# A change to a kernel

A Trainium2 kernel in raw Bass. Each change is traced through the code before it is run; then its result is given, and at the end why.

## The inputs

From the reference program:

~~~python
D_MODEL = 1024
BATCH = 1
SEQ = 512
DEPTH = 2
CHUNK = 64
Q_BLOCK = 128
EPS = 1e-6
SSD_HEAD_DIM = 64
SSD_WIDTH = D_MODEL // 2
SSD_HEADS = SSD_WIDTH // SSD_HEAD_DIM
SSD_GROUPS = 2
SSD_STATE = 64
CONV_WIDTH = 4
XBC_WIDTH = SSD_WIDTH + 2 * SSD_GROUPS * SSD_STATE
POOL_WINDOWS = (2, 4, 8, 16)
POOL_GROUPS = len(POOL_WINDOWS)
POOL_WIDTH = D_MODEL // 4
POOL_GROUP_DIM = POOL_WIDTH // POOL_GROUPS
SB_HEAD_DIM = 64
SB_WIDTH = D_MODEL // 4
SB_HEADS = SB_WIDTH // SB_HEAD_DIM
MIX_WIDTH = SSD_WIDTH + POOL_WIDTH + SB_WIDTH
IN_WIDTH = SSD_WIDTH + XBC_WIDTH + SSD_HEADS + POOL_WIDTH + 3 * SB_WIDTH
PEER_HEADS = 8
PEER_TOPK = 16
N_KEYS = 128
N_EXPERTS = N_KEYS * N_KEYS
PEER_QDIM = 256
PEER_HALF = PEER_QDIM // 2
PEER_BLOCK = 128
kernel_name = "hybrid_ssd_pool_stickbreak_peer"
_drawn_inputs = setup_inputs
def setup_inputs(seed: int = 0):
    key = jax.random.key(seed)
    ks = jax.random.split(key, 22)
    L, D = DEPTH, D_MODEL
    f32 = jnp.float32
    nrm = jax.random.normal
    dt0 = jnp.exp(jax.random.uniform(ks[9], (L, SSD_HEADS), f32,
                                     float(np.log(1e-3)), float(np.log(1e-1))))
    return {
        'x': nrm(ks[0], (BATCH, SEQ, D), f32),
        'c': nrm(ks[1], (BATCH, D), f32),
        'ada_w': nrm(ks[2], (L, D, 6 * D), f32) * (0.5 * D ** -0.5),
        'ada_b': nrm(ks[3], (L, 6 * D), f32) * 0.01,
        'mix_norm_g': 1.0 + 0.05 * nrm(ks[4], (L, D), f32),
        'ffn_norm_g': 1.0 + 0.05 * nrm(ks[5], (L, D), f32),
        'w_in': nrm(ks[6], (L, D, IN_WIDTH), f32) * D ** -0.5,
        'conv_w': nrm(ks[7], (L, CONV_WIDTH, XBC_WIDTH), f32) * CONV_WIDTH ** -0.5,
        'conv_b': nrm(ks[8], (L, XBC_WIDTH), f32) * 0.01,
        'dt_bias': dt0 + jnp.log(-jnp.expm1(-dt0)),
        'a_log': jnp.log(jax.random.uniform(ks[10], (L, SSD_HEADS), f32, 1.0, 16.0)),
        'd_skip': 1.0 + 0.05 * nrm(ks[11], (L, SSD_HEADS), f32),
        'ssd_norm_g': 1.0 + 0.05 * nrm(ks[12], (L, SSD_WIDTH), f32),
        'pool_w': nrm(ks[13], (L, POOL_GROUPS, POOL_GROUP_DIM, POOL_GROUP_DIM), f32) * POOL_GROUP_DIM ** -0.5,
        'pool_scale': 1.0 + 0.1 * nrm(ks[14], (L, POOL_WIDTH), f32),
        'w_out': nrm(ks[15], (L, MIX_WIDTH, D), f32) * MIX_WIDTH ** -0.5,
        'peer_wq': nrm(ks[16], (L, D, PEER_HEADS * PEER_QDIM), f32) * D ** -0.5,
        'peer_keys': nrm(ks[17], (L, PEER_HEADS, 2, N_KEYS, PEER_HALF), f32) * PEER_HALF ** -0.5,
        'peer_u': nrm(ks[18], (L, N_EXPERTS, D), f32) * D ** -0.5,
        'peer_v': nrm(ks[19], (L, N_EXPERTS, D), f32),
        'final_norm_g': 1.0 + 0.05 * nrm(ks[20], (D,), f32),
    }
def setup_inputs(seed=0):
    import zlib
    import numpy as np
    out = dict(_drawn_inputs(seed))
    spreads = {}
    factors = {'conv_b': 3.489}
    for name, (base, spread) in spreads.items():
        noise = np.random.default_rng([zlib.crc32(name.encode()), seed]).standard_normal(out[name].shape)
        drawn = base * np.exp(spread * noise) if base else spread * noise
        out[name] = jnp.asarray(drawn.astype(out[name].dtype))
    for name, factor in factors.items():
        out[name] = (out[name] * factor).astype(out[name].dtype)
    return out
~~~

## The kernel

This version passes the check below. Parts that the changes do not touch are left out, as marked.

~~~python
from contextlib import ExitStack
import concourse.bass as bass
from concourse import mybir
F32 = mybir.dt.float32
F32R = mybir.dt.float32r
U32 = mybir.dt.uint32
ALU = mybir.AluOpType
ACT = mybir.ActivationFunctionType
AX = mybir.AxisListType
P = 128
LAYERS = 2
D = 1024
KT = D // P
T = 512
NT = T // P
EPS = 1e-6
HEADS = 8
# ... lines 18 to 20 left out
N_IN = 18
DT_TILE = 8
LOOSE = XP0
N_OUT = KT
N_Q = 16
N_KEYS = 128
OUT0 = N_IN
WQ0 = OUT0 + N_OUT
U0 = WQ0 + N_Q
EV0 = U0 + N_KEYS
STREAM = EV0 + N_KEYS
TAKEN = EV0
assert EV0 % 2 == 0 and U0 % 2 == 0 and WQ0 % 2 == 0 and OUT0 % 2 == 0
PAD = 16
PJW = PAD + T
# ... lines 36 to 46 left out
TG = P
TD = T - TG
# ... lines 49 to 61 left out
def quads_of(n):
# ... lines 63 to 65 left out
    first = i // 2 * 3 + i % 2
# ... lines 67 to 86 left out
RHS_PARTS = 2 * KT + 1
HI_PARTS = 2 * KT + 2
class Steps:
    def __init__(self, eng, sem, settled=None):
        self.eng, self.sem, self.settled, self.n = eng, sem, settled, 0
    def settle(self):
        self.eng.sem_inc(self.settled, 1)
    def link(self, ins):
        ins.then_inc(self.sem, 1)
        self.n += 1
        self.eng.wait_ge(self.sem, self.n)
def build(nc, xT, cT, final_g, adaw, wst, params, keysT, u_0, u_1, v_0, v_1, g_dram, a_dram, outT):
    u_rows, v_rows = (u_0, u_1), (v_0, v_1)
    ctx = ExitStack()
    with ctx:
        def sb(name, shape, dt=F32, where=ctx):
            return where.enter_context(nc.sbuf_tensor(name, shape, dt))
        def sem(name):
            return ctx.enter_context(nc.semaphore(name))
# ... lines 106 to 109 left out
        ones = sb("ones", [P, P])
# ... lines 111 to 114 left out
        fin_g = sb("fin_g", [P, KT])
        par = sb("par", [P, NPAR])
        mod = sb("mod", [P, 6, KT])
        mod_raw = sb("mod_raw", [P, 6 * KT])
        gs = sb("gs", [P, 2, KT])
        hH = sb("hH", [P, KT, T], F32R)
        hL = sb("hL", [P, KT, T], F32R)
        w_raw = sb("w_raw", [P, RAWS, D])
# ... lines 123 to 128 stand in the diff
        mixer = ExitStack()
        pj = sb("pj", [P, N_IN, PJW], where=mixer)
        h32 = sb("h32", [P, KT, T], where=mixer)
        nrm = sb("nrm", [P, 4, T], where=mixer)
# ... lines 133 to 136 left out
        xbc = sb("xbc", [P, 6, T], where=scan)
# ... lines 138 to 163 left out
        mixed = h32
# ... lines 165 to 185 left out
        sc2 = sb("sc2", [P, NT, N_KEYS], where=r2)
# ... lines 187 to 198 left out
        stage = [sb(f"stage{s}", [P, N_KEYS, GCHUNK], where=r3) for s in range(2)]
        sb("r3_idx", [P, 20256 - 18432], where=r3)
        oneh += [sb(f"oneh{s}", [P, 2, QUAD, P], where=r3) for s in range(2, OH_SLOTS)]
        r3.close()
# ... lines 203 to 213 stand in the diff
        ada_buf = sb("ada_buf", [P, ADA_SLOTS, ADA_COLS], where=late)
        ada_row = sb("ada_row", [P, T], where=late)
        late.close()
        bank = [ctx.enter_context(nc.psum_tensor(f"bank{i}", [P, T], F32)) for i in range(8)]
        s_const = sem("const_ready")
        s_in = sem("inputs_in")
        s_cond = sem("cond_ready")
        s_gate = sem("layer_may_start")
# ... lines 222 to 229 left out
        s_raw = [sem(f"w_raw_in{s}") for s in range(RAWS)]
        s_wh = sem("w_hi_ready")
        s_wl = sem("w_lo_ready")
# ... lines 233 to 241 stand in the diff
        s_rhs = sem("rhs_ready")
        s_dve = sem("dve_steps")
        s_act = sem("act_steps")
# ... lines 245 to 268 left out
        s_st = sem("state_ready")
        s_yt = sem("y_transposed")
# ... lines 271 to 279 stand in the diff
        s_vt = sem("v_tokens_done")
        s_vtv = sem("v_tokens_ready")
# ... lines 282 to 317 left out
        s_fin = sem("result_ready")
        s_ret = sem("result_stored")
        block = ctx.enter_context(nc.Block())
        @block.sync
        def _(sp):
            sp.dma_start(x[:, :, :], xT).then_inc(s_in, 16)
            sp.dma_start(cond[:, :], cT).then_inc(s_in, 16)
            sp.dma_start(fin_g[:, :], final_g).then_inc(s_in, 16)
            def load_w(l, n):
                g = l * STREAM + n
                if g >= RAWS:
                    sp.wait_ge(s_wh, g - RAWS + 1)
                    sp.wait_ge(s_wl, g - RAWS + 1)
                sp.dma_start(w_raw[:, g % RAWS, :], wst[l, n]).then_inc(s_raw[g % RAWS], 16)
            def store_act(l, p):
                sp.wait_ge(s_taken, l * TAKEN + p * 2 + (U0 + 4))
                sp.dma_start(a_dram[p], act_out[:, p % 2, :, :]).then_inc(s_ast[p % 2], 16)
            def load_group(l, g):
                s = g % 2
                if g >= 2:
                    sp.wait_ge(s_cp, l * N_KEYS + (g - 1) * GROUP)
                for q in range(2):
                    sp.wait_ge(s_ast[q], (l * GROUPS + g + 1) * 16)
# ... lines 341 to 345 left out
            for l in range(LAYERS):
                if l == 0:
                    sp.wait_ge(s_gate, 1)
                    sp.dma_start(par[:, :], params[0]).then_inc(s_par, 16)
                for n in range(STREAM):
                    if l > 0 and n == RAWS:
                        sp.wait_ge(s_gate, l + 1)
                        sp.dma_start(par[:, :], params[l]).then_inc(s_par, 16)
                    if n == OUT0 + 5:
                        sp.wait_ge(s_rhs, l * RHS_PARTS + KT + 1)
                        sp.dma_start(keys[:, :, :], keysT[l]).then_inc(s_keys, 16)
                    if n == U0 + 126:
                        for s in range(2):
                            sp.wait_ge(s_gst[s], (l + 1) * (GCHUNKS // 2) * 16)
# ... lines 360 to 362 left out
                    if EV0 + 6 <= n < STREAM - 2 and (n - EV0 + 2) % GROUP == 0:
                        load_group(l, (n - EV0 + 2) // GROUP)
# ... lines 365 to 373 stand in the diff
            pool.memset(ident[:, :], 0.0).then_inc(s_const, 1)
            pool.memset(tri_le[:, :], 1.0).then_inc(s_const, 1)
            pool.memset(tri_ge[:, :], 1.0).then_inc(s_const, 1)
            pool.memset(tri_lt[:, :], 1.0).then_inc(s_const, 1)
            pool.iota(iota[:, :], pattern=[[1, P]], base=0, channel_multiplier=0,
                      allow_small_or_imprecise_dtypes=True).then_inc(s_const, 1)
            pool.iota(inv_count[:, :, :], pattern=[[0, 2], [1, T]], base=1, channel_multiplier=0,
                      allow_small_or_imprecise_dtypes=True).then_inc(s_const, 1)
            pool.wait_ge(s_const, 7)
            pool.affine_select(out=ident[:, :], in_=ident[:, :], compare_op=ALU.not_equal, fill=1.0,
                               base=0, pattern=[[-1, P]], channel_multiplier=1).then_inc(s_const, 1)
            pool.affine_select(out=tri_le[:, :], in_=tri_le[:, :], compare_op=ALU.is_ge, fill=0.0,
                               base=0, pattern=[[1, P]], channel_multiplier=-1).then_inc(s_const, 1)
            pool.affine_select(out=tri_ge[:, :], in_=tri_ge[:, :], compare_op=ALU.is_ge, fill=0.0,
                               base=0, pattern=[[-1, P]], channel_multiplier=1).then_inc(s_const, 1)
            pool.affine_select(out=tri_lt[:, :], in_=tri_lt[:, :], compare_op=ALU.is_gt, fill=0.0,
                               base=0, pattern=[[1, P]], channel_multiplier=-1).then_inc(s_const, 1)
# ... lines 391 to 397 left out
            pool.wait_ge(s_rhs, KT + 1)
# ... lines 399 to 401 left out
            for l in range(LAYERS):
# ... lines 403 to 412 left out
        @block.scalar
        def _(act):
# ... lines 415 to 432 stand in the diff
                    nc.scalar.activation(hH[:, k, :], h32[:, k, :], ACT.Identity,
                                         bias=mod[:, 3 * which, k:k + 1]).then_inc(s_hh, 1)
            def ada_rows(at, i):
                n = at * ADA_SETS + i
                act.wait_ge(s_adat, n * KT + KT)
                if n >= 1:
                    act.wait_ge(s_adam, n)
                nc.scalar.activation(ada_row[:, :], bank[ADA_BANK[at][i]][:, :], ACT.Copy).then_inc(s_arow, 1)
# ... lines 441 to 454 stand in the diff
                    nc.scalar.activation(pj[:, n, PAD:PJW], bank[n % 2][:, :],
                                         ACT.Silu if Z0 <= n < Z0 + 4 else ACT.Copy).then_inc(s_taken, 1)
                    if LOOSE < n <= LOOSE + 6:
                        j = n - LOOSE - 1
                        act.wait_ge(s_conv, l * 6 + j + 1)
                        nc.scalar.activation(xbc[:, j, :], xbc[:, j, :], ACT.Silu).then_inc(s_xbc, 1)
                    if l == 0 and n == KT + 1:
                        ada_rows(0, 1)
                    if n == DT_TILE + 1:
                        act.wait_ge(s_dt1, l + 1)
                        nc.scalar.activation(tiny[:, 3, :], tiny[:, 2, :], ACT.Exp)
                        nc.scalar.activation(tiny[:, 4, 0:HEADS], pcol("a_log"), ACT.Exp).then_inc(s_dt2, 1)
                        act.wait_ge(s_dt3, l + 1)
                        nc.scalar.activation(tiny[:, 6, :], tiny[:, 5, :], ACT.Ln).then_inc(s_dt4, 1)
# ... lines 469 to 471 left out
                nc.scalar.activation(tiny[:, 9, :], tiny[:, 8, :], ACT.Exp)
                nc.scalar.activation(tiny[:, 11, :], tiny[:, 10, :], ACT.Exp)
                nc.scalar.activation(tiny[:, 13, :], tiny[:, 12, :], ACT.Exp).then_inc(s_dec, 1)
                for tt in range(NT):
                    for g in range(2):
                        act.wait_ge(s_seg, l * 8 + tt * 2 + g + 1)
                        nc.scalar.activation(seg[:, g, :], seg[:, g, :], ACT.Exp).then_inc(s_exp, 1)
                def att_logs(h):
# ... lines 480 to 482 left out
                    steps.link(nc.scalar.activation(ez[:, :], zs[h % 2][:, :], ACT.Abs))
                    steps.link(nc.scalar.activation(ez[:, :], ez[:, :], ACT.Exp, scale=-1.0))
                    nc.scalar.activation(ez[:, :], ez[:, :], ACT.Ln, bias=ones[:, 0:1]).then_inc(s_lg, 1)
# ... lines 486 to 493 stand in the diff
                for h in range(SB_HEADS):
                    act.wait_ge(s_arg, l * 4 + h + 1)
                    nc.scalar.activation(arg[h % 2][:, :], arg[h % 2][:, :], ACT.Exp).then_inc(s_w, 1)
                    if h + 2 < SB_HEADS:
                        att_logs(h + 2)
# ... lines 499 to 515 stand in the diff
                    hi(l, WQ0 + n + 2)
                    act.wait_ge(s_sc, l * N_Q + n + 1)
                    nc.scalar.activation(qT[:, s, :], bank[s][:, :], ACT.Copy).then_inc(s_taken, 1)
# ... lines 519 to 522 left out
                for n in range(N_KEYS):
                    for q in quads_of(n):
                        act.wait_ge(s_oh, l * QUADS + q + 1)
                        for t in range(QUAD):
                            oh = oneh[q % OH_SLOTS][:, 1, t, :]
                            ins = nc.scalar.activation(oh, oh, ACT.Copy, scale=idxT[:, 2, q * QUAD + t:q * QUAD + t + 1])
                        ins.then_inc(s_gh, 1)
                    hi(l, U0 + n + 2)
# ... lines 531 to 533 left out
                    nc.scalar.activation(act_out[:, p % 2, n % 2, :], bank[n % 2][:, 0:TD], ACT.Gelu).then_inc(s_taken, 1)
                    if n == 1:
                        act.wait_ge(s_htr, l + 1)
                        for h in range(2):
                            nc.scalar.activation(htok[:, h * T:(h + 1) * T], bank[6 + h][:, :], ACT.Copy).then_inc(s_htv, 1)
                    tt, m = n // PICK_TILES, n % PICK_TILES
                    if tt < NT and m == 6:
                        act.wait_ge(s_shift, l * NT + tt + 1)
                        nc.scalar.activation(bestv[:, :, :], bestv[:, :, :], ACT.Exp).then_inc(s_gexp, 1)
                    if 2 <= tt <= NT and m == 1:
                        act.wait_ge(s_rtt, l * (NT - 1) + tt - 1)
                        nc.scalar.activation(idxT[:, :, (tt - 2) * P:(tt - 1) * P],
                                             bank[2][:, 0:3 * P].rearrange("p (a b) -> p a b", a=3),
                                             ACT.Copy).then_inc(s_idx, 1)
                    for q in quads_of(n):
# ... lines 549 to 552 left out
                        nc.scalar.activation(
                            stage[c % 2][:, :, i * QUAD:(i + 1) * QUAD].rearrange("p e t -> p t e"),
                            bank[2 + q % 2][:, :].rearrange("p (t e) -> p t e", t=QUAD),
                            ACT.Copy).then_inc(s_gv, 1)
# ... lines 557 to 560 left out
                    if n >= N_KEYS - 2:
                        b = n - (N_KEYS - 2)
                        act.wait_ge(s_cp, l * N_KEYS + b + 1)
                        nc.scalar.activation(c_hi[:, b, :], coef[:, b, :], ACT.Copy).then_inc(s_chi, 1)
                act.wait_ge(s_gd, l * GATHERS + UG)
                nc.scalar.activation(gcoef[:, :], gact[:, :], ACT.Gelu).then_inc(s_ga, 1)
                for b in range(N_KEYS):
# ... lines 568 to 601 stand in the diff
            pe.sem_inc(s_gv, 2)
            pe.wait_ge(s_const, 11)
            pe.wait_ge(s_cond, 1)
            for l in range(LAYERS):
                def ada_chunk(at, c):
                    n = at * ADA_CHUNKS + c
                    i, k = c // KT, c % KT
                    pe.wait_ge(s_ada[n % ADA_SLOTS], (n // ADA_SLOTS + 1) * 16)
                    for j in range(ADA_GROUPS):
                        last = mm(bank[ADA_BANK[at][i]][32 * j:32 * j + 32, :],
                                  tiny[:, 0, k:k + 1].broadcast_to([P, 32]),
                                  ada_buf[:, n % ADA_SLOTS, j * T:(j + 1) * T], start=(k == 0), stop=(k == KT - 1))
                    last.then_inc(s_adat, 1)
                def modulation(at, i, b):
                    pe.wait_ge(s_arow, at * ADA_SETS + i + 1)
                    out = bank[b][:, i * 2 * KT:(i + 1) * 2 * KT].rearrange("p (j m) -> p m j", m=T // P)
# ... lines 618 to 634 stand in the diff
                pe.wait_ge(s_h32, l + 1)
                w_dt = pcol("w_dt").rearrange("p (k h) -> p k h", k=KT)
                for tt in range(NT):
                    for k in range(KT):
                        last = mm(bank[4][:, tt * HEADS:(tt + 1) * HEADS], h32[:, k, tt * P:(tt + 1) * P],
                                  w_dt[:, k, :], start=(k == 0), stop=(k == KT - 1))
                last.then_inc(s_dtm, 1)
                for n in range(DT_TILE, N_IN):
                    project(l, n, n % 2)
                    if l == 0:
                        if n <= 2 * KT:
                            ada_chunk(0, KT + n - 1)
                        if n == DT_TILE + 2:
                            modulation(0, 1, 5)
                if l == 0:
                    modulation(0, 2, 5)
                pe.wait_ge(s_dta, l + 1)
                mm(bank[5][:, 64:96], tri_le[:, :], tiny[:, 7, :], start=True, stop=True)
                mm(bank[5][:, 96:128], ones[:, :], tiny[:, 7, :], start=True, stop=True).then_inc(s_acs, 1)
# ... lines 654 to 670 left out
                pe.wait_ge(s_taken, l * TAKEN + N_IN + 2)
# ... lines 672 to 764 left out
                for g in range(2):
                    for k in range(2):
                        last = mm(bank[g][:, :], ones[:, :], y_tok[:, 2 * g + k, :], start=(k == 0), stop=(k == 1))
                    last.then_inc(s_yss, 1)
# ... lines 769 to 776 left out
                pe.wait_ge(s_rhs, l * RHS_PARTS + KT + 1)
                steps.settle()
                for n in range(N_OUT):
# ... lines 780 to 786 stand in the diff
                    pe.wait_ge(s_scv, l * N_Q + n + 1)
                    for tt in range(NT):
# ... lines 789 to 797 stand in the diff
                        if n == 1:
                            modulation(1, 0, 4)
                if l == 0:
                    ada_chunk(1, ADA_CHUNKS - 1)
                scores(N_Q - 1, 1)
                if l == 0:
                    modulation(1, 1, 4)
                def u_tile(n, s):
                    project(l, U0 + n, s, tokens=slice(TG, T))
# ... lines 807 to 848 left out
                def v_block(b, j, first=False, final=False):
                    pe.wait_ge(s_wh, l * STREAM + b + (EV0 + 1))
                    pe.wait_ge(s_wl, l * STREAM + b + (EV0 + 1))
                    pe.wait_ge(s_coef, l * N_KEYS + b + 1)
                    for k in range(KT):
                        for w, c in ((w_hi, c_hi), (w_hi, c_lo), (w_lo, c_hi)):
                            last = mm(bank[k][:, TG:T], w[j % 2][:, k, :], c[:, j, :],
                                      start=(first and w is w_hi and c is c_hi), stop=(final and w is w_lo))
# ... lines 857 to 862 left out
                    last.then_inc(s_tile, 1)
                pe.wait_ge(s_taken, l * TAKEN + TAKEN + 2)
# ... lines 865 to 867 left out
                for j in range(GROUP):
                    v_block(j, j, first=(j == 0))
                with pe.Fori(1, GROUPS - 1) as g:
                    for j in range(GROUP):
# ... lines 872 to 878 stand in the diff
            link = steps.link
            v = nc.vector
            def lo(l, n):
                g = l * STREAM + n
                if g == LAYERS * STREAM or g == LAYERS * STREAM + 1:
                    return
                if g >= 2:
                    dve.wait_ge(s_tile, g - 1)
                dve.wait_ge(s_wh, g + 1)
# ... lines 888 to 912 stand in the diff
            ins.then_inc(s_const, 1)
            dve.wait_ge(s_const, 12)
# ... lines 915 to 920 stand in the diff
                    lo(0, 0)
# ... lines 922 to 934 stand in the diff
                    ins = v.tensor_scalar(h32[:, k, :], h32[:, k, :], mod[:, 0, k:k + 1], None, ALU.add)
                ins.then_inc(s_h32, 1)
                q = lambda n: tiny[:, n, :]
                def conv(j):
                    dve.wait_ge(s_taken, l * TAKEN + (XS0 + j + 3))
                    src = lambda w: pj[:, XS0 + j, PAD - 3 + w:PJW - 3 + w]
                    link(v.tensor_scalar(xbc[:, j, :], src(0), cw[:, j, 0:1], pcol("conv_b")[:, j:j + 1],
                                         ALU.mult, ALU.add))
                    for w in (1, 2):
                        link(v.scalar_tensor_tensor(xbc[:, j, :], src(w), cw[:, j, w:w + 1], xbc[:, j, :],
                                                    ALU.mult, ALU.add))
                    v.scalar_tensor_tensor(xbc[:, j, :], src(3), cw[:, j, 3:4], xbc[:, j, :],
                                           ALU.mult, ALU.add).then_inc(s_conv, 1)
                def time_step():
                    dve.wait_ge(s_dtm, l + 1)
                    bias = pcol("dt_bias").unsqueeze(1).broadcast_to([P, NT, HEADS])
# ... lines 951 to 954 left out
                    v.tensor_scalar(q(5), q(3), 1.0, None, ALU.add).then_inc(s_dt3, 1)
# ... lines 956 to 970 left out
                for n in range(N_IN):
# ... lines 972 to 976 left out
                    if n == LOOSE + 6:
                        dve.wait_ge(s_taken, l * TAKEN + (XP0 + 1 + 3))
                        link(v.tensor_tensor(pool_a[:, :, 1:], xp[:, :, 1:], xp[:, :, :PJW - 1], ALU.add))
                        link(v.tensor_tensor(pool_b[:, :, 3:], pool_a[:, :, 3:], pool_a[:, :, 1:PJW - 2], ALU.add))
                    if n == LOOSE + 7:
                        for p0, j, src in ((0, 0, pool_a), (64, 0, pool_b)):
                            v.tensor_tensor(pooled[p0:p0 + 64, j, :], src[p0:p0 + 64, j, PAD:], inv_count[p0:p0 + 64, j, :], ALU.mult)
                        link(v.tensor_tensor(pool_c[:, 1, 7:], pool_b[:, 1, 7:], pool_b[:, 1, 3:PJW - 4], ALU.add))
                    if n == LOOSE + 8:
                        link(v.tensor_tensor(pool_a[:, 1, 15:], pool_c[:, 1, 15:], pool_c[:, 1, 7:PJW - 8], ALU.add))
                        for p0, j, src in ((0, 1, pool_c), (64, 1, pool_a)):
                            ins = v.tensor_tensor(pooled[p0:p0 + 64, j, :], src[p0:p0 + 64, j, PAD:], inv_count[p0:p0 + 64, j, :], ALU.mult)
# ... lines 989 to 993 left out
                    dve.wait_ge(s_adam, ADA_SETS)
                sums = bank[5] if l == 0 else mod_raw
# ... lines 996 to 1001 stand in the diff
                dve.wait_ge(s_pm, l + 1)
                for j in range(2):
                    ins = v.tensor_scalar(mixed[:, 4 + j, :], bank[6 + j][:, :], pcol("pool_scale")[:, j:j + 1], None, ALU.mult)
                ins.then_inc(s_pmv, 1)
                def by_head(n, tt):
                    return tiny[:, n, tt * HEADS:(tt + 1) * HEADS].unsqueeze(2).broadcast_to([P, HEADS, HD])
# ... lines 1008 to 1026 left out
                for tt in range(NT):
                    for g in range(2):
# ... lines 1029 to 1031 left out
                        sums = tiny[:, 8, tt * HEADS + 4 * g:tt * HEADS + 4 * g + 4].unsqueeze(2).broadcast_to([P, 4, P])
# ... lines 1033 to 1063 left out
                    else:
# ... lines 1065 to 1068 left out
                        v.tensor_tensor(y_tok[:, tt, :], y_tok[:, tt, :], bank[3][:, :], ALU.add).then_inc(s_yv, 1)
                dve.wait_ge(s_taken, l * TAKEN + N_IN + 2)
                for j in range(4):
                    dve.wait_ge(s_yt, l * 4 + j + 1)
                    link(v.scalar_tensor_tensor(xbc[:, j, :], xbc[:, j, :], pcol("d_skip")[:, j:j + 1],
                                                bank[2 + j][:, :], ALU.mult, ALU.add))
                    v.tensor_tensor(xbc[:, j, :], xbc[:, j, :], pj[:, Z0 + j, PAD:PJW], ALU.mult).then_inc(s_ygv, 1)
# ... lines 1076 to 1080 left out
                def att_keep(h):
                    dve.wait_ge(s_lg, l * 4 + h + 1)
                    lk = nlk[h % 2]
                    link(v.scalar_tensor_tensor(lk[:, :], zs[h % 2][:, :], 0.0, ez[:, :], ALU.max, ALU.add))
# ... lines 1085 to 1087 left out
                def att_taken(h):
                    r = slice(64 * (h % 2), 64 * (h % 2) + 64)
                    dve.wait_ge(s_ay, l * 4 + h + 1)
                    v.tensor_copy(mixed[r, 6 + h // 2, :], bank[h % 2][r, :]).then_inc(s_ayv, 1)
# ... lines 1092 to 1100 stand in the diff
                        att_scaled(1)
                        att_keep(0)
                    else:
                        ins.then_inc(s_ymix, 1)
                dve.wait_ge(s_ymix, l + 1)
                att_keep(1)
                for h in range(SB_HEADS):
# ... lines 1108 to 1123 left out
                    if h == 0:
                        dve.wait_ge(s_hh, l * HI_PARTS + (KT + 1))
                        v.tensor_tensor(hL[:, 0:6, :], mixed[:, 0:6, :], hH[:, 0:6, :].bitcast(F32), ALU.subtract)
                    if h >= 1:
                        att_taken(h - 1)
                att_taken(SB_HEADS - 1)
                dve.wait_ge(s_hh, l * HI_PARTS + (KT + 2))
# ... lines 1131 to 1141 stand in the diff
                                ALU.add).then_inc(s_hsh, 1)
                each = lambda f: [f(tt) for tt in range(NT)][-1]
                def best_keys(n, s):
                    sc = lambda tt: bank[2 + s][:, tt * P:(tt + 1) * P]
                    dve.wait_ge(s_sc, l * N_Q + n + 3)
                    steps.settle()
                    link(each(lambda tt: v.max(v16[:, s, tt, 0:8], sc(tt))))
                    steps.settle()
# ... lines 1150 to 1153 left out
                    steps.settle()
                    link(each(lambda tt: v.max(v16[:, s, tt, 8:16], sc2[:, tt, :])))
                    steps.settle()
# ... lines 1157 to 1165 left out
                def gather_u(k):
                    n = l * GATHERS + k
                    dve.wait_ge(s_g[n % RING], (n // RING + 1) * 16)
                    v.tensor_tensor_reduce(ring[:, n % RING, :], ring[:, n % RING, :], htok[:, :], 1.0, 0.0,
                                           ALU.mult, ALU.add, gact[:, k:k + 1]).then_inc(s_gd, 1)
# ... lines 1171 to 1188 left out
                for tt in range(NT):
# ... lines 1190 to 1235 left out
                    if tt == 0:
                        v.scalar_tensor_tensor(gidx[:, :], route[:, 0, :], float(N_KEYS), route[:, 1, :],
                                               ALU.mult, ALU.add).then_inc(s_gidx, 1)
# ... lines 1239 to 1252 left out
                def coef_low(b):
                    dve.wait_ge(s_chi, l * N_KEYS + b + 1)
# ... lines 1255 to 1258 left out
                for n in range(NT * PICK_TILES, N_KEYS):
# ... lines 1260 to 1266 left out
                    if n >= N_KEYS - 2:
                        coefs(n - (N_KEYS - 2))
                    lo(l, U0 + n + 2)
                    if n >= N_KEYS - 2:
                        coef_low(n - (N_KEYS - 2))
                    if l == 0 and n == NT * PICK_TILES:
                        dve.wait_ge(s_adam, 2 * ADA_SETS)
                        v.tensor_copy(mod_raw[:, :], bank[4][:, 0:6 * KT]).then_inc(s_modr, 1)
                assert k == UG
                k = 0
                for b in range(N_KEYS):
                    if b + 2 < N_KEYS:
# ... lines 1279 to 1281 left out
                        link(v.tensor_tensor(gcoef[:, :], gcoef[:, :], ggate[:, :], ALU.mult))
                    for _ in range(V_GATHERS[b]):
                        gather_v(k)
# ... lines 1285 to 1291 stand in the diff
                    if k < KT - 1:
# ... lines 1293 to 1306 stand in the diff
    from concourse.bass_utils import run_bass_kernel_spmd
    a = {k: np.asarray(v) for k, v in inputs.items()}
    L = LAYERS
# ... lines 1310 to 1319 left out
    u = a["peer_u"].reshape(L, N_KEYS, N_KEYS, KT, P).transpose(0, 2, 4, 3, 1)
    ev = a["peer_v"].reshape(L, N_KEYS, N_KEYS, D).transpose(0, 2, 1, 3).reshape(L, N_KEYS, P, KT, P)
# ... lines 1322 to 1350 left out
    out = nc.dram_tensor("outT", (P, KT, T), F32, kind="ExternalOutput").ap()
# ... lines 1352 to 1355 left out
~~~

## The check

Each version is built for the chip and then run in the instruction-level simulator with its race detector on. The run must end, and the outputs must be finite and agree with the reference within bounds. A version can fail by a data race, a semaphore race, a deadlock, NaN or inf, wrong values, a read of memory that it has not written, or a refusal by the build. The simulator fills memory that was never written with NaN and refuses most reads of bytes that still belong to an earlier tile. The race detector takes semaphore waits and drains, with what follows from them, as order. Queue order serves between TensorE's matmuls and transposes, except in the row-tile case below; on another engine it does not order a compute instruction's write after an earlier compute instruction's read, whatever the distance. It also counts as data races, when nothing orders them, two engines on one PSUM bank and 32-partition quadrant, reads included; two matmuls from different row tiles of one tiling mode into one bank and quadrant; and two Pool instructions in which different Q7 cores both read or both write the same 16 partitions, the cores being counted from each operand's start partition. A wait on an engine's compute instruction covers its earlier compute instructions. Most reads of SBUF or PSUM bytes last written under another tensor's name are refused, padding included.

## Change 1, to the kernel above

~~~diff
--- before.py
+++ after.py
@@ -123,6 +123,7 @@
         w_hi = [sb(f"w_hi{s}", [P, KT, P], F32R) for s in range(2)]
         w_lo = [sb(f"w_lo{s}", [P, KT, P], F32R) for s in range(2)]
         tiny = sb("tiny", [P, 16, 32])
+        ssd_g = tiny[:, 0, 16:20]
         def pcol(name, n=None):
             a, w = PCOL[name]
             return par[:, a:a + w]
@@ -203,11 +204,11 @@
         ex = ExitStack()
         gates = [sb(f"gates{s}", [P, GCHUNKS, GROUP, GCHUNK], where=ex) for s in range(2)]
         act_in = [sb(f"act_in{s}", [P, 2, 2, TD], where=ex) for s in range(2)]
-        coef = sb("coef", [P, 2, TD], where=ex)
         c_hi = sb("c_hi", [P, GROUP, TD], F32R, where=ex)
         c_lo = sb("c_lo", [P, GROUP, TD], F32R, where=ex)
-        sb("ex_pad", [P, 13312 - 9984], where=ex)
+        sb("ex_to_nrm", [P, 13600 - 9216], where=ex)
         vacc = sb("vacc", [P, D], where=ex)
+        coef = sb("coef", [P, 2, TD], where=ex)
         ex.close()
         late = ExitStack()
         sb("late_pad", [P, 22912], where=late)
@@ -233,9 +234,10 @@
         s_tile = sem("tile_done")
         s_taken = sem("tile_taken")
         s_sq = sem("squares_ready")
+        s_gsum = sem("square_group_sums_done")
+        s_part = sem("square_group_sums_taken")
         s_ssum = sem("square_sum_done")
-        s_var = sem("variance_ready")
-        s_root = sem("root_ready")
+        s_x = sem("x_updated")
         s_nrm = sem("normed_ready")
         s_h32 = sem("modulated_ready")
         s_hh = sem("rhs_hi_ready")
@@ -271,9 +273,7 @@
         s_ygv = sem("y_gated")
         s_ysq = sem("y_squares_ready")
         s_yss = sem("y_square_sum_done")
-        s_yvar = sem("y_variance_ready")
         s_ymix = sem("y_and_pool_mixed_ready")
-        s_yroot = sem("y_root_ready")
         s_pool = sem("pooled_ready")
         s_pm = sem("pool_mixed_done")
         s_pmv = sem("pool_mixed_taken")
@@ -365,9 +365,10 @@
                     load_w(l, n)
                     if U0 + 6 <= n < EV0 + 6 and n % 2 == 0:
                         store_act(l, (n - U0 - 6) // 2)
-            sp.wait_ge(s_fin, 1)
-            sp.dma_start(outT, x[:, :, :]).then_inc(s_ret, 16)
-            sp.wait_ge(s_ret, 16)
+            for k in range(KT):
+                sp.wait_ge(s_fin, k + 1)
+                sp.dma_start(outT[:, k, :], x[:, k, :]).then_inc(s_ret, 16)
+            sp.wait_ge(s_ret, KT * 16)
         @block.gpsimd
         def _(pool):
             pool.memset(ones[:, :], 1.0).then_inc(s_const, 1)
@@ -415,18 +416,18 @@
             steps = Steps(act, s_act)
             def hi(l, n):
                 g = l * STREAM + n
-                if g == LAYERS * STREAM or g == LAYERS * STREAM + 1:
+                if g == LAYERS * STREAM:
                     return
                 act.wait_ge(s_raw[g % RAWS], (g // RAWS + 1) * 16)
                 if g >= 2:
                     act.wait_ge(s_tile, g - 1)
                 nc.scalar.activation(w_hi[g % 2][:, :, :].rearrange("p a b -> p (a b)"), w_raw[:, g % RAWS, :],
                                      ACT.Copy).then_inc(s_wh, 1)
-            def norm_squares(k0, k1):
-                nc.scalar.activation(h32[:, k0:k1, :], x[:, k0:k1, :], ACT.Square).then_inc(s_sq, 1)
-            def root(sem_in, val, src, dst, sem_out):
-                act.wait_ge(sem_in, val)
-                nc.scalar.activation(dst, src, ACT.Sqrt).then_inc(sem_out, 1)
+            def norm_square(k):
+                nc.scalar.activation(h32[:, k, :], x[:, k, :], ACT.Square).then_inc(s_sq, 1)
+            def norm_part(m):
+                act.wait_ge(s_gsum, m + 1)
+                nc.scalar.activation(nrm[:, 1, :], bank[2][:, :], ACT.Copy, scale=1.0 / 32).then_inc(s_part, 1)
             def normed_hi(l, which):
                 for k in range(KT):
                     act.wait_ge(s_nrm, l * 2 * KT + (which * KT + k + 1))
@@ -441,14 +442,18 @@
             act.wait_ge(s_in, 48)
             nc.scalar.activation(tiny[:, 0, 0:KT], cond[:, :], ACT.Silu).then_inc(s_cond, 1)
             for l in range(LAYERS):
-                act.wait_ge(s_gate, l + 1)
-                for k in range(0, KT, 2):
-                    norm_squares(k, k + 2)
+                if l == 0:
+                    act.wait_ge(s_gate, 1)
+                for k in range(KT):
+                    if l > 0:
+                        act.wait_ge(s_x, (l - 1) * KT + k + 1)
+                    norm_square(k)
                 if l == 0:
                     hi(0, 0)
-                    hi(0, 1)
+                hi(l, 1)
+                norm_part(2 * l)
+                if l == 0:
                     ada_rows(0, 0)
-                root(s_var, l * 2 + 1, nrm[:, 0, :], nrm[:, 1, :], s_root)
                 normed_hi(l, 0)
                 for n in range(N_IN):
                     hi(l, n + 2)
@@ -486,8 +491,6 @@
                 act.wait_ge(s_ygv, l * 4 + 4)
                 nc.scalar.activation(y_tok[:, :, :], xbc[:, 0:4, :], ACT.Square).then_inc(s_ysq, 1)
                 att_logs(0)
-                root(s_yvar, l * 2 + 1, nrm[:, 0, :], nrm[:, 1, :], s_yroot)
-                root(s_yvar, l * 2 + 2, nrm[:, 0, :], nrm[:, 1, :], s_yroot)
                 att_logs(1)
                 act.wait_ge(s_ymix, l + 1)
                 nc.scalar.activation(hH[:, 0:6, :], mixed[:, 0:6, :], ACT.Copy).then_inc(s_hh, 1)
@@ -499,17 +502,18 @@
                 act.wait_ge(s_ayv, l * 4 + 4)
                 nc.scalar.activation(hH[:, 6:8, :], mixed[:, 6:8, :], ACT.Copy).then_inc(s_hh, 1)
                 for n in range(N_OUT):
-                    hi(l, OUT0 + n + 2)
-                    if n % 2 == 1:
+                    if n >= 1:
                         act.wait_ge(s_rhs, l * RHS_PARTS + KT + 1)
-                        if n >= 3:
-                            act.wait_ge(s_taken, l * TAKEN + (OUT0 + n - 2 + 3))
-                            norm_squares(n - 3, n - 1)
+                        act.wait_ge(s_taken, l * TAKEN + OUT0 + n + 2)
+                        norm_square(n - 1)
+                    if n < N_OUT - 1:
+                        hi(l, OUT0 + n + 2)
                 act.wait_ge(s_taken, l * TAKEN + WQ0 + 2)
-                norm_squares(N_OUT - 2, N_OUT)
+                norm_square(KT - 1)
+                hi(l, WQ0 + 1)
+                norm_part(2 * l + 1)
                 if l == 0:
                     ada_rows(1, 0)
-                root(s_var, l * 2 + 2, nrm[:, 0, :], nrm[:, 1, :], s_root)
                 normed_hi(l, 1)
                 for n in range(N_Q):
                     s = n % 2
@@ -568,34 +572,50 @@
                     if b + 2 < N_KEYS:
                         act.wait_ge(s_cp, l * N_KEYS + b + 3)
                         nc.scalar.activation(c_hi[:, (b + 2) % GROUP, :], coef[:, b % 2, :], ACT.Copy).then_inc(s_chi, 1)
-                    hi(l, EV0 + b + 2)
-            act.wait_ge(s_gate, LAYERS + 1)
-            for k in range(0, KT, 2):
-                norm_squares(k, k + 2)
-            root(s_var, LAYERS * 2 + 1, nrm[:, 0, :], nrm[:, 1, :], s_root)
+                    if b < N_KEYS - 1:
+                        hi(l, EV0 + b + 2)
+            for k in range(KT):
+                act.wait_ge(s_x, (LAYERS - 1) * KT + k + 1)
+                norm_square(k)
+            norm_part(2 * LAYERS)
         @block.tensor
         def _(pe):
             mm = nc.tensor.matmul
             steps = Steps(pe, None, s_pset)
-            def project(l, n, s, rhs=None, tokens=None):
+            def project(l, n, s, tokens=None):
                 t = slice(0, T) if tokens is None else tokens
                 pe.wait_ge(s_wh, l * STREAM + n + 1)
                 pe.wait_ge(s_wl, l * STREAM + n + 1)
                 pe.wait_ge(s_taken, l * TAKEN + n + 1)
                 for k in range(KT):
-                    if rhs is not None:
-                        pe.wait_ge(s_rhs, rhs + k + 1)
                     for a, b in ((w_hi, hH), (w_hi, hL), (w_lo, hH)):
                         last = mm(bank[s][:, 0:t.stop - t.start], a[s][:, k, :], b[:, k, t],
                                   start=(k == 0 and a is w_hi and b is hH),
                                   stop=(k == KT - 1 and a is w_lo))
                 last.then_inc(s_tile, 1)
-            def norm_sum(first):
+            def project_pair(l, n, rhs):
+                pe.wait_ge(s_wh, l * STREAM + n + 2)
+                pe.wait_ge(s_wl, l * STREAM + n + 2)
+                pe.wait_ge(s_taken, l * TAKEN + n + 2)
                 for k in range(KT):
-                    if k % 2 == 0:
-                        pe.wait_ge(s_sq, first + k // 2 + 1)
-                    last = mm(bank[2][:, :], ones[:, :], h32[:, k, :], start=(k == 0), stop=(k == KT - 1))
-                last.then_inc(s_ssum, 1)
+                    pe.wait_ge(s_rhs, rhs + k + 1)
+                    for s in range(2):
+                        for a, b in ((w_hi, hH), (w_hi, hL), (w_lo, hH)):
+                            last = mm(bank[s][:, :], a[s][:, k, :], b[:, k, :],
+                                      start=(k == 0 and a is w_hi and b is hH),
+                                      stop=(k == KT - 1 and a is w_lo))
+                        if k == KT - 1:
+                            last.then_inc(s_tile, 1)
+            def norm_groups(m, k0):
+                pe.wait_ge(s_sq, m * KT + k0 + 4)
+                for j in range(4):
+                    last = mm(bank[2][32 * j:32 * j + 32, :], ones[:, 0:32], h32[:, k0 + j, :],
+                              start=(k0 == 0), stop=(k0 > 0))
+                if k0 > 0:
+                    last.then_inc(s_gsum, 1)
+            def norm_total(m):
+                pe.wait_ge(s_part, m + 1)
+                mm(bank[3][:, :], ones[:, :], nrm[:, 1, :], start=True, stop=True).then_inc(s_ssum, 1)
             pe.sem_inc(s_taken, 2)
             pe.sem_inc(s_scv, 2)
             pe.sem_inc(s_sc, 2)
@@ -618,17 +638,21 @@
                     for m in range(T // P):
                         ins = mm(out[:, m, :], ada_row[:, m * P:(m + 1) * P], ident[:, 0:P:P // ADA_GROUPS], start=True, stop=True)
                     ins.then_inc(s_adam, 1)
-                pe.wait_ge(s_gate, l + 1)
                 if l == 0:
                     for c in range(KT // 2):
                         ada_chunk(0, c)
-                norm_sum(l * KT)
+                norm_groups(2 * l, 0)
+                norm_groups(2 * l, 4)
                 if l == 0:
                     for c in range(KT // 2, KT):
                         ada_chunk(0, c)
-                    modulation(0, 0, 3)
-                project(l, 0, 0, rhs=l * RHS_PARTS)
-                for n in range(1, DT_TILE):
+                norm_total(2 * l)
+                if l == 0:
+                    modulation(0, 0, 4)
+                project_pair(l, 0, l * RHS_PARTS)
+                if l == 0:
+                    ada_chunk(0, KT)
+                for n in range(2, DT_TILE):
                     project(l, n, n % 2)
                     if l == 0:
                         ada_chunk(0, KT + n - 1)
@@ -780,7 +804,10 @@
                     project(l, OUT0 + n, n % 2)
                     if l == 0:
                         ada_chunk(1, n)
-                norm_sum(l * KT + KT // 2)
+                    if n == N_OUT - 3:
+                        norm_groups(2 * l + 1, 0)
+                norm_groups(2 * l + 1, 4)
+                norm_total(2 * l + 1)
                 pe.wait_ge(s_keys, (l + 1) * 16)
                 def scores(n, s):
                     pe.wait_ge(s_taken, l * TAKEN + n + (WQ0 + 3))
@@ -789,9 +816,10 @@
                         last = mm(bank[2 + s][:, tt * P:(tt + 1) * P], qT[:, s, tt * P:(tt + 1) * P],
                                   keys[:, n, :], start=True, stop=True)
                     last.then_inc(s_sc, 1)
-                project(l, WQ0, 0, rhs=l * RHS_PARTS + KT + 1)
+                project_pair(l, WQ0, l * RHS_PARTS + KT + 1)
                 for n in range(N_Q - 1):
-                    project(l, WQ0 + n + 1, (n + 1) % 2)
+                    if n >= 1:
+                        project(l, WQ0 + n + 1, (n + 1) % 2)
                     scores(n, n % 2)
                     if l == 0:
                         ada_chunk(1, KT + n)
@@ -872,7 +900,9 @@
                         v_block(g * GROUP + j, j)
                 for j in range(GROUP):
                     v_block(N_KEYS - GROUP + j, j, final=(j == GROUP - 1))
-            norm_sum(LAYERS * KT)
+            norm_groups(2 * LAYERS, 0)
+            norm_groups(2 * LAYERS, 4)
+            norm_total(2 * LAYERS)
         @block.vector
         def _(dve):
             steps = Steps(dve, s_dve, s_dset)
@@ -888,25 +918,26 @@
                 v.tensor_tensor(w_lo[g % 2][:, :, :].rearrange("p a b -> p (a b)"), w_raw[:, g % RAWS, :],
                                 w_hi[g % 2][:, :, :].rearrange("p a b -> p (a b)").bitcast(F32),
                                 ALU.subtract).then_inc(s_wl, 1)
-            def inv_root(psum, count, sem_var, sem_root, root_val):
-                v.tensor_scalar(nrm[:, 0, :], psum, 1.0 / count, EPS, ALU.mult, ALU.add).then_inc(sem_var, 1)
-                dve.wait_ge(sem_root, root_val)
-                link(v.reciprocal(nrm[:, 2, :], nrm[:, 1, :]))
-                link(v.tensor_tensor(nrm[:, 3, :], nrm[:, 2, :], nrm[:, 2, :], ALU.mult))
-                link(v.tensor_tensor(nrm[:, 3, :], nrm[:, 3, :], nrm[:, 0, :], ALU.mult))
-                link(v.tensor_scalar(nrm[:, 3, :], nrm[:, 3, :], -0.5, 1.5, ALU.mult, ALU.add))
-                link(v.tensor_tensor(nrm[:, 2, :], nrm[:, 2, :], nrm[:, 3, :], ALU.mult))
-            def normed(l, which):
-                dve.wait_ge(s_ssum, l * 2 + which + 1)
-                inv_root(bank[2][:, :], D, s_var, s_root, l * 2 + which + 1)
+            def inv_root(psum, count):
+                link(v.tensor_scalar(nrm[:, 2, :], psum, count * EPS, -0.5, ALU.add, ALU.mult))
+                link(v.scalar_tensor_tensor(nrm[:, 3, :], nrm[:, 2, :], -0.5, nrm[:, 2, :], ALU.mult, ALU.mult))
+                link(v.scalar_tensor_tensor(nrm[:, 3, :], psum, count * EPS, nrm[:, 3, :], ALU.add, ALU.mult))
+                link(v.scalar_tensor_tensor(nrm[:, 2, :], nrm[:, 3, :], 1.5, nrm[:, 2, :], ALU.add, ALU.mult))
+            def normed(m):
+                dve.wait_ge(s_ssum, m + 1)
+                inv_root(bank[3][:, :], D)
             def modulated(l, which):
-                for k in range(KT):
+                def scaled(k):
                     v.scalar_tensor_tensor(h32[:, k, :], x[:, k, :], gs[:, which, k:k + 1], nrm[:, 2, :],
                                            ALU.mult, ALU.mult).then_inc(s_nrm, 1)
+                scaled(0)
+                scaled(1)
                 for k in range(KT):
                     dve.wait_ge(s_hh, l * HI_PARTS + (which * (KT + 2) + k + 1))
                     v.scalar_tensor_tensor(hL[:, k, :], h32[:, k, :], mod[:, 3 * which, k:k + 1],
                                            hH[:, k, :].bitcast(F32), ALU.add, ALU.subtract).then_inc(s_rhs, 1)
+                    if k + 2 < KT:
+                        scaled(k + 2)
             dve.wait_ge(s_const, 11)
             for j, p0, w in ((0, 0, 2), (0, 64, 4), (1, 0, 8), (1, 64, 16)):
                 ins = v.tensor_scalar(inv_count[p0:p0 + 64, j, :], inv_count[p0:p0 + 64, j, :], float(w), None, ALU.min)
@@ -915,6 +946,7 @@
             v.reciprocal(inv_count[:, :, :], inv_count[:, :, :]).then_inc(s_const, 1)
             dve.wait_ge(s_const, 13)
             dve.wait_ge(s_in, 48)
+            v.tensor_scalar(fin_g[:, :], fin_g[:, :], float(D) ** 0.5, None, ALU.mult)
             v.memset(tiny[:, 15, 0:1], 0.0).then_inc(s_gate, 1)
             for l in range(LAYERS):
                 if l == 0:
@@ -922,13 +954,15 @@
                     lo(0, 1)
                 dve.wait_ge(s_par, (l + 1) * 16)
                 v.memset(pj[:, :, 0:PAD], 0.0)
-                normed(l, 0)
+                v.tensor_scalar(ssd_g, pcol("ssd_g"), (2.0 * P) ** 0.5, None, ALU.mult)
                 if l == 0:
                     dve.wait_ge(s_adam, 1)
                 m1 = mod[:, 0:2, :].rearrange("p a b -> p (a b)")
-                sums = bank[3] if l == 0 else mod_raw
+                sums = bank[4] if l == 0 else mod_raw
                 link(v.tensor_tensor(m1, sums[:, 0:2 * KT], pcol("ada_b")[:, 0:2 * KT], ALU.add))
                 link(v.scalar_tensor_tensor(gs[:, 0, :], mod[:, 1, :], 1.0, pcol("g_mix"), ALU.add, ALU.mult))
+                link(v.tensor_scalar(gs[:, 0, :], gs[:, 0, :], float(D) ** 0.5, None, ALU.mult))
+                normed(2 * l)
                 modulated(l, 0)
                 dve.wait_ge(s_rhs, l * RHS_PARTS + KT)
                 for k in range(KT):
@@ -996,6 +1030,7 @@
                 m2 = mod[:, 2:6, :].rearrange("p a b -> p (a b)")
                 link(v.tensor_tensor(m2, sums[:, 2 * KT:6 * KT], pcol("ada_b")[:, 2 * KT:6 * KT], ALU.add))
                 link(v.scalar_tensor_tensor(gs[:, 1, :], mod[:, 4, :], 1.0, pcol("g_ffn"), ALU.add, ALU.mult))
+                link(v.tensor_scalar(gs[:, 1, :], gs[:, 1, :], float(D) ** 0.5, None, ALU.mult))
                 link(v.tensor_copy(q(8), bank[5][:, 64:96]))
                 v.tensor_copy(q(12), bank[5][:, 96:128])
                 v.tensor_tensor(q(10), bank[5][:, 96:128], q(8), ALU.subtract).then_inc(s_acv, 1)
@@ -1092,9 +1127,9 @@
                 att_scaled(0)
                 for g in range(2):
                     dve.wait_ge(s_yss, l * 2 + g + 1)
-                    inv_root(bank[g][:, :], 2 * P, s_yvar, s_yroot, l * 2 + g + 1)
+                    inv_root(bank[g][:, :], 2 * P)
                     for j in (2 * g, 2 * g + 1):
-                        ins = v.scalar_tensor_tensor(mixed[:, j, :], xbc[:, j, :], pcol("ssd_g")[:, j:j + 1],
+                        ins = v.scalar_tensor_tensor(mixed[:, j, :], xbc[:, j, :], ssd_g[:, j:j + 1],
                                                      nrm[:, 2, :], ALU.mult, ALU.mult)
                     if g == 0:
                         link(ins)
@@ -1131,11 +1166,13 @@
                 v.tensor_tensor(hL[:, 6:8, :], mixed[:, 6:8, :], hH[:, 6:8, :].bitcast(F32),
                                 ALU.subtract).then_inc(s_rhs, 1)
                 for k in range(N_OUT):
-                    lo(l, OUT0 + k + 2)
+                    if k < N_OUT - 1:
+                        lo(l, OUT0 + k + 2)
                     dve.wait_ge(s_tile, l * STREAM + OUT0 + k + 1)
                     v.scalar_tensor_tensor(x[:, k, :], bank[k % 2][:, :], mod[:, 2, k:k + 1], x[:, k, :],
                                            ALU.mult, ALU.add).then_inc(s_taken, 1)
-                normed(l, 1)
+                lo(l, WQ0 + 1)
+                normed(2 * l + 1)
                 modulated(l, 1)
                 dve.wait_ge(s_rhs, l * RHS_PARTS + RHS_PARTS)
                 v.tensor_tensor(h32[:, :, 0:TG], h32[:, :, 0:TG], mod[:, 3, :].unsqueeze(2).broadcast_to([P, KT, TG]),
@@ -1285,7 +1322,7 @@
                         k += 1
                     if b + 2 < N_KEYS:
                         coef_low(b + 2)
-                    if b < N_KEYS - 1:
+                    if b < N_KEYS - 2:
                         lo(l, EV0 + b + 2)
                 assert k == UG
                 for k in range(KT):
@@ -1293,14 +1330,16 @@
                         dve.wait_ge(s_out, l * (KT - 1) + k + 1)
                     else:
                         dve.wait_ge(s_tile, l * STREAM + STREAM)
-                    link(v.scalar_tensor_tensor(x[:, k, :], bank[k][:, :], mod[:, 5, k:k + 1], x[:, k, :],
-                                                ALU.mult, ALU.add))
+                    v.scalar_tensor_tensor(x[:, k, :], bank[k][:, :], mod[:, 5, k:k + 1], x[:, k, :],
+                                           ALU.mult, ALU.add).then_inc(s_x, 1)
+                dve.wait_ge(s_x, (l + 1) * KT)
                 v.memset(tiny[:, 15, 0:1], 0.0).then_inc(s_gate, 1)
+                lo(l, STREAM)
                 lo(l, STREAM + 1)
-            normed(LAYERS, 0)
+            normed(2 * LAYERS)
             for k in range(KT):
-                ins = v.scalar_tensor_tensor(x[:, k, :], x[:, k, :], fin_g[:, k:k + 1], nrm[:, 2, :], ALU.mult, ALU.mult)
-            ins.then_inc(s_fin, 1)
+                v.scalar_tensor_tensor(x[:, k, :], x[:, k, :], fin_g[:, k:k + 1], nrm[:, 2, :],
+                                       ALU.mult, ALU.mult).then_inc(s_fin, 1)
 def kernel(**inputs):
     import numpy as np
     import concourse.bacc as bacc
~~~

### Trace

1. Hunks in order.
   - `ssd_g` becomes a view of `tiny[:, 0, 16:20]`.
   - `coef` moves behind a pad and `vacc`.
   - Semaphores `s_gsum`, `s_part` and `s_x` replace the variance and root ones.
   - The result is stored per `k`.
   - ScalarE: one square per `k`, `norm_part` (bank 2 to `nrm[:, 1]`), no `Sqrt`, and `hi` calls moved.
   - TensorE: `project_pair`, `norm_groups` (bank 2, four column tiles), `norm_total` (bank 3), first modulation to bank 4, one ada chunk moved.
   - VectorE: new `inv_root`, `scaled` interleaved with `hL`, square-root factors folded into `gs`, `fin_g` and `ssd_g`, per-`k` `s_x` and `s_fin`, and moved `lo` calls.

2. Space. The elements before the old pad total 9984 including `coef` (2*384 = 768), so 9216 remain, and the pad ends at 13600. In `mixer`, `pj` is 18*528 = 9504 and `h32` is 4096, so `nrm` starts at 13600. `vacc` takes 13600..14624 (`nrm` rows 0, 1) and `coef` 14624..15392 (rows 2, 3). All lies below `nrm`'s end at 15648, so nothing grows.

3. Do early squares of layer 1 hit live bytes? `norm_square(0)` waits for `s_x` 1, which needs only the first `s_out`, while TensorE may still read `c_hi` and `c_lo`. Those lie below 9216, under `pj`. `h32` covers 9504..13600, only the pad. The read of `x[:, k]` follows its own `s_x`. `norm_part` needs all eight squares, hence `s_x` for k = 7 and `s_tile` at STREAM. No overlap in the printed layout.

4. Group sums. For k0 = 0, quadrant j of bank 2 starts with chunk j; for k0 = 4 it adds chunk 4+j. The zero region on trn2 is the bank times the written quadrants, as the Trainium skill's PSUM page states, so four starts in four quadrants do not clear each other. Stationary `ones[:, 0:32]` gives 32 equal rows per quadrant. `scale=1.0 / 32` and a sum over 128 rows with `ones` give the full sum S of 1024 squares in bank 3. All four have K = 128, so no row-tile conflict arises. Bank 2 is reread only after `s_gsum`.

5. Counts of `s_sq`: eight per norm, two norms per layer. `norm_groups(m, k0)` waits for m*8+k0+4: 4 and 8 for m = 0, 12 and 16 for m = 1, 36 and 40 at the end. ScalarE gives 16+16+8 = 40, so the counts match.

6. Out-projection loop. ScalarE at n = 1 waits for `s_taken` OUT0+3: 2 preset, OUT0, and k = 0 taken. VectorE at k = 0 needs `hi(OUT0+2)`, issued at n = 0 without that wait. At k = 4, `lo(OUT0+6)` needs ScalarE n = 4, which waits for k = 3 taken: already done. At the end k = 7 skips `lo`. ScalarE waits for WQ0+2, squares chunk 7, then issues `hi(WQ0+1)`, which VectorE's `lo(l, WQ0 + 1)` follows. TensorE after n = 5 waits for square 3, issued at n = 4. No cycle.

7. Stream ends. `hi` at b = 126 handles STREAM, and b = 127 is skipped. `hi(1, 1)` handles STREAM+1 after the squares. VectorE stops at b = 125 with STREAM-1, then does STREAM and STREAM+1 after `s_x`. On the last layer `hi` returns for 2*STREAM, and `lo` returns for both. `project_pair` waits for `s_wh` n+2 and `s_taken` n+2, which are both reached. In layer 0, `s_adam` 1 precedes `normed`; TensorE issues `norm_total`, whose `s_part` ScalarE gives before `ada_rows`, so both advance.

8. `modulated`: `scaled(0)` and `scaled(1)` let ScalarE reach `s_hh` 1 and 2. After each `hL` k, `scaled(k+2)` follows, ending with scaled(7) at k = 5. `scaled` overwrites squares that TensorE finished reading before `s_ssum`. This is ordered.

9. Operands of `inv_root`: each instruction has at most one PSUM input, `psum`, and writes SBUF. Each goes through `link`, which waits on its own completion. They are legal.

10. What does `inv_root` compute? The scale factors tell what is wanted: `gs` and `fin_g` carry `float(D) ** 0.5`, and `ssd_g` carries `(2.0 * P) ** 0.5`, so `nrm[:, 2]` must be (S + count*EPS)^-0.5. Let a = psum + count*EPS. The first line ends in `count * EPS, -0.5, ALU.add, ALU.mult`, so y0 = -0.5*a, a product and not a power. The next lines give -0.5*y0*y0, times a, then (that + 1.5)*y0: one Newton step y1 = y0*(1.5 - 0.5*a*y0*y0). Such a step needs y0 already near a^-0.5.

11. Numbers. `x` is standard normal, so a is near 1024 and y0 near -512. Then 0.5*1024*262144 = 1.34e8, and y1 is about (-512)*(-1.34e8) = 6.9e10. The wanted value is 0.031. Could a later factor cancel it? `gs` is multiplied by 32, so `h32` is near 2e12 instead of 1. Nothing printed divides it out.

12. Finite or not? The weights have unit-gain scale, so the projections are near 1e12. `pj[:, Z0 + j]` after Silu stays near 1e12 for positive inputs, and `xbc` after conv and Silu likewise. The line `v.tensor_tensor(xbc[:, j, :], xbc[:, j, :], pj[:, Z0 + j, PAD:PJW], ALU.mult)` gives at least about 1e24 where both are positive, even from the `d_skip` term alone. Then `nc.scalar.activation(y_tok[:, :, :], xbc[:, 0:4, :], ACT.Square)` gives about 1e48, above fp32's 3.4e38: inf. The scan products (B, C, x, dt) may overflow sooner, but their lines are left out.

13. Onward, TensorE sums inf in banks 0 and 1, and `inv_root` gives y0 = -inf and y1 = +inf. `mixed` takes a product with inf, where zeros give NaN, and `hL` subtracts inf from inf: NaN. The output cannot stay finite.

14. Remaining places. `fin_g` and `ssd_g` are written on VectorE, with many linked steps before their reads. `ssd_g` avoids columns 0:KT used for `cond`. Output stores wait for `s_fin` k+1 and end at KT*16. No fault there.

15. Weighing: no deadlock, race or refusal appears in the printed lines. The certain fault is the multiply by -0.5 where a power of -0.5 is needed. It inflates the first norm by twelve orders of magnitude and overflows at the latest at the gated square of layer 0. Forecast: inf or NaN on the way, with finite wrong values as the lesser alternative.

Verdict before the run: it produces NaN or inf (chance of passing: 3 in 100).

### Result

The version produced NaN or inf.

~~~text
NonfiniteError: bank3 has 32622 nonfinite elements, 49.7772216796875%
~~~

## Trying a fix

Step 10 found the fault; steps 11 and 12 predict the overflow. The message counts 32622 nonfinite elements, about 49.8 percent of `bank3`, likely in the layer 0 scan. A repair needs `a` to the power -0.5 as seed; patching `inv_root` mends every norm.

~~~diff
--- before.py
+++ after.py
@@ -920,5 +920,5 @@
                                 ALU.subtract).then_inc(s_wl, 1)
             def inv_root(psum, count):
-                link(v.tensor_scalar(nrm[:, 2, :], psum, count * EPS, -0.5, ALU.add, ALU.mult))
+                link(v.tensor_scalar(nrm[:, 2, :], psum, count * EPS, -0.5, ALU.add, ALU.pow))
                 link(v.scalar_tensor_tensor(nrm[:, 3, :], nrm[:, 2, :], -0.5, nrm[:, 2, :], ALU.mult, ALU.mult))
                 link(v.scalar_tensor_tensor(nrm[:, 3, :], psum, count * EPS, nrm[:, 3, :], ALU.add, ALU.mult))
~~~

With the power in place, the seed is already near the inverse root, and the three following instructions refine it by one Newton step. The square-root factors in `gs`, `fin_g` and `ssd_g` then restore the mean. No count, wait or space total changes. The remaining risks are the build's acceptance of the power operation and a race later in the kernel that the early stop hid; the printed waits show none. Chance of passing: 93 in 100.

The patched version was refused by the build.

~~~text
DOES NOT COMPILE: (TensorScalarPtr: I-15164)Source Kernel "kernel:"File "kernel.py",line 922 [INTERNAL_ERROR] [NCC_IXCG864] ISA check failed
 6# 0x0000556307FF859B in bin/walrus_driver
[cut]
~~~

### A second try, on top of the first

The first try fell short: its cause stands, but its patch was refused before any run. The message, cut at the end, names `TensorScalarPtr` at `kernel.py` line 922 with `ISA check failed`. Counting from the hunk that starts at 918, line 922 is the first `link` of `inv_root`, where only `ALU.pow` replaced `ALU.mult`; with the product the build passed. So the power form is what is refused, and a seed kept on VectorE must come from arithmetic that VectorE accepts. Read as an integer, the word of a positive fp32 is nearly linear in its logarithm, so -0.5 times it plus 1597463007 is the word of a root seed about 3.4 percent off. Three Newton steps are then needed: about 1.8e-3, 5e-6, then rounding. Restoring `Sqrt` would undo the removed ScalarE round trip.

~~~diff
--- before.py
+++ after.py
@@ -920,8 +920,11 @@
                                 ALU.subtract).then_inc(s_wl, 1)
             def inv_root(psum, count):
-                link(v.tensor_scalar(nrm[:, 2, :], psum, count * EPS, -0.5, ALU.add, ALU.pow))
-                link(v.scalar_tensor_tensor(nrm[:, 3, :], nrm[:, 2, :], -0.5, nrm[:, 2, :], ALU.mult, ALU.mult))
-                link(v.scalar_tensor_tensor(nrm[:, 3, :], psum, count * EPS, nrm[:, 3, :], ALU.add, ALU.mult))
-                link(v.scalar_tensor_tensor(nrm[:, 2, :], nrm[:, 3, :], 1.5, nrm[:, 2, :], ALU.add, ALU.mult))
+                link(v.tensor_scalar(nrm[:, 2, :], psum, count * EPS, None, ALU.add))
+                link(v.tensor_scalar(nrm[:, 2, :].bitcast(U32), nrm[:, 2, :].bitcast(U32), -0.5, 1597463007.0,
+                                     ALU.mult, ALU.add))
+                for _ in range(3):
+                    link(v.scalar_tensor_tensor(nrm[:, 3, :], nrm[:, 2, :], -0.5, nrm[:, 2, :], ALU.mult, ALU.mult))
+                    link(v.scalar_tensor_tensor(nrm[:, 3, :], psum, count * EPS, nrm[:, 3, :], ALU.add, ALU.mult))
+                    link(v.scalar_tensor_tensor(nrm[:, 2, :], nrm[:, 3, :], 1.5, nrm[:, 2, :], ALU.add, ALU.mult))
             def normed(m):
                 dve.wait_ge(s_ssum, m + 1)
~~~

The seed uses only multiply and add. VectorE converts integers to fp32, which rounds the word by at most 64, far below the seed's own error. Each step is linked, so `s_dve` counts itself, and each instruction has one PSUM input. The sum stays positive through `EPS`. The new risk is the `U32` view as input and output of one arithmetic instruction, in the build or in its conversion; a race hidden so far is less likely. Chance of passing: 80 in 100.

The patched version passed the check.

The pass confirms the integer-word seed with three Newton steps, and that the build takes the `U32` view; it was not run on a chip. It cures the fault in every norm through `inv_root`. It gives up the four-instruction form: eleven linked instructions replace it. "each instruction has one PSUM input" is false: the seed line and two of each step's three read no `psum`. The `Sqrt` round trip stays out.

## Why change 1 failed

The deciding rule is arithmetic in the code: a Newton step refines a seed that is already near the root and cannot make one. Before the change, `Sqrt` on ScalarE and `v.reciprocal` supplied that seed. The refused try adds a limit of the build: it took this `tensor_scalar` with `ALU.mult` but not with `ALU.pow`. A chip would compute the same overflow from the failing version's operations (not run).

The trace in hindsight. Steps 10 and 11 decided it, and both recount correctly, as do the offsets 13600 and 14624 and the 40 increments of `s_sq`.

Step 12's bound of 1e24 from the `d_skip` term is an estimate that sets aside the left-out scan term. Its remark that the scan products may overflow sooner fits the report, though the message does not name the instruction. The message does not test the closing remark on `mixed` in step 13. The patched version leaves the group sums, square order and `coef` layout as they were and passes, so those doubts close for the check.

To carry over. When a square root is replaced by a short sequence on another engine, put one real input through it: check that the seed operation yields something near the root before crediting the Newton step that follows. Check too that the build accepts the seed operation.
